# A change to a kernel

A Trainium2 kernel in Tile. Each change is traced through the code before it is run; then its result is given, and at the end why.

## The inputs

From the reference program:

~~~python
D_MODEL = 1024
BATCH = 1
SEQ = 512
DEPTH = 2
HEAD_DIM = 64
N_SLOTS = 8
DILATED_GROUPS = ((128, 1), (512, 4), (2048, 16))
N_GROUPS = len(DILATED_GROUPS)
HALF_SPAN = 64
BLK = 64
ATT_WIDTH = N_SLOTS * HEAD_DIM
QKV_WIDTH = N_GROUPS * 3 * ATT_WIDTH
ALIBI_MAX = 8.0
POOL_WINDOWS = (2, 4, 8, 16)
POOL_GROUP = 128
POOL_WIDTH = len(POOL_WINDOWS) * POOL_GROUP
IN_WIDTH = QKV_WIDTH + POOL_WIDTH + 2 * D_MODEL
D_FF = -(-8 * D_MODEL // (3 * 256)) * 256
ALPHA = (2 * DEPTH) ** 0.25
BETA = (8 * DEPTH) ** -0.25
LN_EPS = 1e-5
N_MOD = 6
kernel_name = "hybrid_dilated_attn_pool_deepnorm_adaln"
_drawn_inputs = setup_inputs
def setup_inputs(seed: int = 0) -> dict:
    key = jax.random.key(seed)
    ks = jax.random.split(key, 20)
    f32 = jnp.float32
    nrm = lambda k, shape, s: jax.random.normal(k, shape, f32) * s
    L = DEPTH
    return {
        "x": nrm(ks[0], (BATCH, SEQ, D_MODEL), 1.0),
        "c": nrm(ks[1], (BATCH, D_MODEL), 1.0),
        "w_ada": nrm(ks[2], (L, D_MODEL, N_MOD * D_MODEL), 0.2 * D_MODEL ** -0.5),
        "b_ada": nrm(ks[3], (L, N_MOD * D_MODEL), 0.01),
        "w_in": nrm(ks[4], (L, D_MODEL, IN_WIDTH), D_MODEL ** -0.5),
        "w_pool_mix": nrm(ks[5], (L, len(POOL_WINDOWS), POOL_GROUP, POOL_GROUP), POOL_GROUP ** -0.5),
        "pool_scale": 1.0 + nrm(ks[6], (L, POOL_WIDTH), 0.1),
        "w_att_out": nrm(ks[7], (L, ATT_WIDTH, D_MODEL), ATT_WIDTH ** -0.5),
        "w_pool_out": nrm(ks[8], (L, POOL_WIDTH, D_MODEL), POOL_WIDTH ** -0.5),
        "w_o": nrm(ks[9], (L, D_MODEL, D_MODEL), BETA * D_MODEL ** -0.5),
        "ln1_g": 1.0 + nrm(ks[10], (L, D_MODEL), 0.05),
        "ln1_b": nrm(ks[11], (L, D_MODEL), 0.02),
        "w_ffn_in": nrm(ks[12], (L, D_MODEL, 2 * D_FF), D_MODEL ** -0.5),
        "w_ffn_out": nrm(ks[13], (L, D_FF, D_MODEL), BETA * D_FF ** -0.5),
        "ln2_g": 1.0 + nrm(ks[14], (L, D_MODEL), 0.05),
        "ln2_b": nrm(ks[15], (L, D_MODEL), 0.02),
    }
def setup_inputs(seed=0):
    import zlib
    import numpy as np
    out = dict(_drawn_inputs(seed))
    spreads = {}
    factors = {'b_ada': 6.908}
    for name, (base, spread) in spreads.items():
        noise = np.random.default_rng([zlib.crc32(name.encode()), seed]).standard_normal(out[name].shape)
        drawn = base * np.exp(spread * noise) if base else spread * noise
        out[name] = __import__('jax').numpy.asarray(drawn.astype(out[name].dtype))
    for name, factor in factors.items():
        out[name] = (out[name] * factor).astype(out[name].dtype)
    return out
~~~

## The kernel

This version passes the check below.

~~~python
import math
from contextlib import ExitStack
import numpy as np
import concourse.bacc as bacc
import concourse.bass as bass
import concourse.tile as tile
from concourse import mybir
from concourse._compat import with_exitstack
from concourse.bass_utils import run_bass_kernel_spmd
F32 = mybir.dt.float32
F32R = mybir.dt.float32r
AF = mybir.ActivationFunctionType
ALU = mybir.AluOpType
D = 1024
S = 512
L = 2
HD = 64
NH = 8
NG = 3
RATES = (1, 4, 16)
SPAN = 64
ATT = NH * HD
WINDOWS = (2, 4, 8, 16)
DFF = 2816
P = 128
KD = D // P
KF = DFF // P
NT = S // P
ALPHA = (2 * L) ** 0.25
EPS = 1e-5
NEG = -1e30
NRES = 5
NW = 8
def slope(g, h):
    return 2.0 ** (-8.0 * (8 * g + h + 1) / 24.0)
class Net:
    def __init__(self, ctx, tc, a):
        self.tc = tc
        self.nc = tc.nc
        self.a = a
        pool = lambda name, bufs, **k: ctx.enter_context(tc.tile_pool(name=name, bufs=bufs, **k))
        self.cst = pool("cst", 1)
        self.sb = pool("sb", 1)
        self.ps = pool("ps", 1, space=bass.MemoryType.PSUM)
        self.dr = pool("dr", 1, space=bass.MemoryType.DRAM)
        self.n = 0
        self.plan = self.chunks()
        self.raws, self.ready = {}, {}
        self.pos = 0
        self.attn, self.ada, self.later = [], [], []
    def chunks(self):
        a, out = self.a, []
        res = lambda k: "w" if k < 4 else "g"
        for l in range(L):
            out += [(a["w_in"][l, k], res(k)) for k in range(KD)]
            out += [(a["w_in"][l, k], "w") for k in range(8, 12)]
            out += [(a["w_in"][l, k], "w") for k in range(36, 40)]
            out += [(a["w_in"][l, k], "w") for k in range(12, 36)]
            for m in range(8):
                if m % 2 == 0:
                    out.append((a["w_pool_out"][l, m // 2], "w"))
                out.append((a["w_in"][l, 48 + m], "w"))
            out += [(a["w_in"][l, 40 + m], "w") for m in range(8)]
            out += [(a["w_att_out"][l, m], "w") for m in range(4)]
            out += [(a["w_o"][l, k], res(k)) for k in range(KD)]
            out += [(a["w_ffn_in"][l, m], "w") for m in range(2 * KF)]
            out += [(a["w_ffn_out"][l, k], res(k - KF + NRES) if k >= KF - NRES else "w") for k in range(KF)]
        return out
    def prefetch(self, loads, splits):
        n = len(self.plan)
        for i in range(min(n, self.pos + loads)):
            if i not in self.raws and i not in self.ready:
                self.raws[i] = self.chunk(self.plan[i][0])
        for i in range(min(n, self.pos + splits)):
            if i not in self.ready:
                raw = self.raws.pop(i)
                if self.plan[i][1] == "w":
                    hi, lo = (self.t("w", [P, D], F32R, NW) for _ in range(2))
                else:
                    hi, lo = self.g([P, D], F32R), self.g([P, D], F32R)
                self.split(hi, lo, raw)
                self.ready[i] = (hi, lo)
    def weights(self, loads=4, splits=3):
        self.prefetch(max(loads, 1), max(splits, 1))
        w = self.ready[self.pos]
        self.ready[self.pos] = True
        self.pos += 1
        return w
    def defer(self, n, fn):
        self.later.append([n, fn])
    def slot(self):
        due, keep = [], []
        for e in self.later:
            e[0] -= 1
            (due if e[0] <= 0 else keep).append(e)
        self.later = keep
        for e in due:
            e[1]()
        self.attn = [g for g in self.attn if next(g, True) is None]
        while self.ada:
            if next(self.ada[0], True) is None:
                break
            self.ada.pop(0)
    def drain(self):
        while self.later or self.attn or self.ada:
            self.slot()
    def name(self, s):
        self.n += 1
        return f"{s}_{self.n}"
    def t(self, tag, shape, dt, bufs):
        return self.sb.tile(shape, dt, tag=tag, name=self.name(tag), bufs=bufs)
    def g(self, shape=(P, 2, S), dt=F32):
        return self.t("g", list(shape), dt, 25)
    def bank(self, tag="mm"):
        return self.ps.tile([P, S], F32, tag=tag, name=self.name(tag), bufs={"mm": 4, "s": 2, "pt": 2}[tag])
    def consts(self):
        nc, a = self.nc, self.a
        self.ident = self.cst.tile([P, P], F32, name="ident")
        self.ones = self.cst.tile([P, P], F32, name="ones")
        self.eps = self.cst.tile([P, 1], F32, name="eps")
        self.silc = self.cst.tile([P, KD], F32, name="silc")
        self.tab = self.cst.tile([P, 4, 256], F32, name="tab")
        self.qsc = self.cst.tile([P, 8], F32, name="qsc")
        self.edge = self.cst.tile([P, 4, 2, 8], F32, name="edge")
        self.bcol = self.cst.tile([P, L, 32], F32, name="bcol")
        self.pcol = self.cst.tile([P, L, 4], F32, name="pcol")
        self.mod = self.cst.tile([P, L, 32], F32, name="modc")
        nc.gpsimd.memset(self.ones, 1.0)
        nc.gpsimd.memset(self.eps, EPS)
        nc.scalar.dma_start(out=self.silc, in_=a["c"])
        nc.scalar.dma_start(out=self.ident, in_=a["k_ident"])
        nc.scalar.dma_start(out=self.bcol, in_=a["b_col"])
        nc.scalar.activation(self.silc, self.silc, AF.Silu)
        nc.vector.tensor_scalar(self.bcol.rearrange("p l (k e) -> p l k e", e=2)[:, :, :, 1], self.bcol.rearrange("p l (k e) -> p l k e", e=2)[:, :, :, 1], 1.0, None, op0=ALU.add)
    def more_consts(self):
        nc, a = self.nc, self.a
        nc.gpsimd.dma_start(out=self.qsc, in_=a["k_qsc"])
        nc.gpsimd.dma_start(out=self.tab, in_=a["k_tab"])
        nc.gpsimd.dma_start(out=self.edge, in_=a["k_edge"])
        nc.gpsimd.dma_start(out=self.pcol, in_=a["p_col"])
    def chunk(self, src):
        raw = self.t("raw", [P, D], F32, 4)
        self.nc.sync.dma_start(out=raw, in_=src)
        return raw
    def split(self, dst_hi, dst_lo, src):
        self.nc.scalar.copy(dst_hi, src)
        self.nc.vector.tensor_sub(dst_lo, src, dst_hi.bitcast(F32))
    def ada_acc(self, l, grp, ahead=True):
        nc = self.nc
        acc = self.t("acc", [P, 256], F32, 4)
        for c in range(2):
            raw = self.chunk(self.a["w_ada"][l, 2 * grp + c])
            if ahead:
                yield
            for kk in range(4):
                w, s = raw[:, kk * 256 : kk * 256 + 256], self.silc[:, 4 * c + kk : 4 * c + kk + 1]
                if c == 0 and kk == 0:
                    nc.vector.tensor_scalar(acc, w, s, None, op0=ALU.mult)
                else:
                    nc.vector.scalar_tensor_tensor(acc, w, s, acc, op0=ALU.mult, op1=ALU.add)
        if ahead:
            yield
        return acc
    def ada_cols(self, l, grp, ahead=True, tag="pt"):
        nc = self.nc
        acc = yield from self.ada_acc(l, grp, ahead)
        pb = self.bank(tag)
        for j in range(2):
            nc.tensor.matmul(pb[:, j : j + 1], lhsT=acc[:, j * P : j * P + P], rhs=self.ones[:, 0:1], start=True, stop=True)
        c = slice(2 * grp, 2 * grp + 2)
        self.last = nc.vector.tensor_add(self.mod[:, l, c], pb[:, 0:2], self.bcol[:, l, c])
    def mod_cols(self, l, which):
        for k in range(KD):
            yield from self.ada_cols(l, 8 * which + k)
    def mod_row(self, l, which, out):
        nc = self.nc
        row = self.g([P, D])
        out.append(row)
        nc.gpsimd.dma_start(out=row, in_=self.a["b_row"][l, which : which + 1, :].broadcast_to([P, D]))
        for q in range(4):
            acc = yield from self.ada_acc(l, 16 + 4 * which + q)
            pb = self.bank("pt")
            nc.tensor.matmul(pb[:, 0:256], lhsT=self.ones, rhs=acc, start=True, stop=True)
            r = row[:, q * 256 : q * 256 + 256]
            self.last = nc.vector.scalar_tensor_tensor(r, pb[:, 0:256], 1.0, r, op0=ALU.add, op1=ALU.add)
    def after(self, inst):
        info = mybir.DependencyInfo(mybir.DependencyClass.NoSync, mybir.DependencyReason.DATA)
        self.tc.add_manual_dep(inst.ins, self.last.ins.name, info, reason="banks")
    def mm3(self, out, whi, wlo, xhi, xlo, first, last):
        mm = self.nc.tensor.matmul
        mm(out, lhsT=whi, rhs=xhi, start=first, stop=False)
        mm(out, lhsT=whi, rhs=xlo, start=False, stop=False)
        mm(out, lhsT=wlo, rhs=xhi, start=False, stop=last)
    def proj(self, out, w, x, ks, woff=0, cols=slice(None)):
        hi, lo = w
        for i, k in enumerate(ks):
            o = woff + i * P
            xk = x(k)
            self.mm3(out[:, cols], hi[:, o : o + P], lo[:, o : o + P], xk[:, 0, cols], xk[:, 1, cols], i == 0, i == len(ks) - 1)
    def rstd(self, ss):
        nc = self.nc
        r = self.t("rs", [P, 1], F32, 4)
        ve = self.t("ve", [P, 1], F32, 4)
        tmp = self.t("nt", [P, 1], F32, 4)
        nc.scalar.activation(r, ss, AF.Sqrt, bias=self.eps, scale=1.0 / D)
        nc.vector.tensor_scalar(ve, ss, 1.0 / D, EPS, op0=ALU.mult, op1=ALU.add)
        nc.vector.reciprocal(r, r)
        nc.vector.scalar_tensor_tensor(tmp, r, ve, r, op0=ALU.mult, op1=ALU.mult)
        nc.vector.tensor_scalar(tmp, tmp, -0.5, 1.5, op0=ALU.mult, op1=ALU.add)
        nc.vector.tensor_mul(r, r, tmp)
        return r
    def stats(self, x, sm, junk):
        nc = self.nc
        nm = self.t("nm", [P, 1], F32, 4)
        ss = self.t("ss", [P, 1], F32, 4)
        nc.vector.tensor_scalar(nm, sm, -1.0 / D, None, op0=ALU.mult)
        nc.scalar.activation(junk, x, AF.Square, bias=nm, scale=1.0, accum_out=ss)
        return nm, self.rstd(ss)
    def norm0(self, x, sm):
        nc = self.nc
        hn = self.g([P, D])
        nm, r = self.stats(x, sm, hn)
        nc.vector.tensor_mul(nm, nm, r)
        nc.scalar.activation(hn, x, AF.Identity, bias=nm, scale=r)
        return hn
    def new_h(self):
        self.hA = [self.t("h", [P, 4, 2, S], F32R, 2) for _ in range(2)]
    def h(self, k):
        return self.hA[k // 4][:, k % 4]
    def h_from(self, hn, t, l, which):
        nc = self.nc
        for b in range(2):
            pb = self.bank("pt" if b else "s")
            for i in range(4):
                k = 4 * b + i
                nc.tensor.transpose(pb[:, i * P : i * P + P], hn[:, k * P : k * P + P], self.ident)
            tmp = self.t("q0", [P, 4, P], F32, 2)
            for i in range(4):
                m = 16 * which + 2 * (4 * b + i)
                sh, sc = self.mod[:, l, m : m + 1], self.mod[:, l, m + 1 : m + 2]
                src = pb[:, i * P : i * P + P]
                if b == 0:
                    nc.vector.tensor_scalar(tmp[:, i, :], src, sc, sh, op0=ALU.mult, op1=ALU.add)
                else:
                    nc.scalar.activation(tmp[:, i, :], src, AF.Identity, bias=sh, scale=sc)
            hh = self.hA[b]
            self.split(hh[:, :, 0, t * P : t * P + P], hh[:, :, 1, t * P : t * P + P], tmp)
    def first_h(self):
        nc = self.nc
        xin = self.a["x"].rearrange("(i r) d -> r i d", r=NT)
        hnT = [self.g([P, 2, S]) for _ in range(4)]
        for t in range(NT):
            x = self.g([P, D])
            nc.sync.dma_start(out=x, in_=xin[t])
            hn = self.g([P, D])
            sm = self.t("sm", [P, 1], F32, 4)
            nc.scalar.activation(hn, x, AF.Identity, accum_out=sm)
            nm, r = self.stats(x, sm, hn)
            nc.vector.tensor_scalar(hn, x, nm, r, op0=ALU.add, op1=ALU.mult)
            for b in range(2):
                pb = self.bank("pt" if b else "s")
                for i in range(4):
                    k = 4 * b + i
                    nc.tensor.transpose(pb[:, i * P : i * P + P], hn[:, k * P : k * P + P], self.ident)
                for i in range(2):
                    o = hnT[2 * b + i][:, :, t * P : t * P + P]
                    s = pb[:, i * 2 * P : (i + 1) * 2 * P].rearrange("p (a n) -> p a n", a=2)
                    if i == 0:
                        nc.vector.tensor_copy(o, s)
                    else:
                        nc.scalar.copy(o, s)
        return hnT
    def first_h_tile(self, hnT, k):
        nc = self.nc
        hh = self.h(k)
        src = hnT[k // 2][:, k % 2, :]
        nc.vector.tensor_scalar(src, src, self.mod[:, 0, 2 * k + 1 : 2 * k + 2], self.mod[:, 0, 2 * k : 2 * k + 1], op0=ALU.mult, op1=ALU.add)
        self.split(hh[:, 0, :], hh[:, 1, :], src)
    def values(self, l, hnT, pend):
        nc = self.nc
        self.vb = [self.g([P, 2, S]) for _ in range(NT)]
        w, pv = {}, {}
        def part(k, p, g):
            hh, tk, c = self.h(k), slice(p * P, p * P + P), slice(g * S, g * S + S)
            mm = nc.tensor.matmul
            mm(pv[p, g], lhsT=hh[:, 0, tk], rhs=w[k][0][:, c], start=k == 0, stop=False)
            mm(pv[p, g], lhsT=hh[:, 0, tk], rhs=w[k][1][:, c], start=False, stop=False)
            mm(pv[p, g], lhsT=hh[:, 1, tk], rhs=w[k][0][:, c], start=False, stop=k == KD - 1)
        def done(p, g):
            if (p + g) % 2:
                nc.vector.tensor_copy(self.vb[p][:, g, :], pv[p, g])
            else:
                nc.scalar.copy(self.vb[p][:, g, :], pv[p, g])
        if hnT is not None:
            first = [(p, g) for g in range(2) for p in range(NT)][:7]
            for (p, g), tag in zip(first, ["mm"] * 4 + ["s"] * 2 + ["pt"]):
                pv[p, g] = self.bank(tag)
            for k in range(KD):
                for _ in self.ada_cols(0, k, False):
                    pass
                self.first_h_tile(hnT, k)
                w[k] = self.weights(1, 1)
                for p, g in first:
                    part(k, p, g)
            for p, g in first:
                done(p, g)
            rest = [(3, 1)]
        else:
            for k in range(KD):
                w[k] = self.weights(1, 1)
            rest = [(p, g) for p in range(NT) for g in range(2)]
        for p, g in rest:
            pv[p, g] = self.bank()
            for k in range(KD):
                part(k, p, g)
            if g and pend:
                pend.pop(0)()
            done(p, g)
        self.vs = [self.g([P, 2, S]) for _ in range(3)]
        def shifted(j, vp):
            for b, tag in enumerate(("s", "pt")):
                sh = range(4) if b == 0 else range(4, 5)
                pt = self.bank(tag)
                for i, s in enumerate(sh):
                    nc.tensor.transpose(pt[:, i * P : i * P + P], vp[:, s].rearrange("d p i -> d (p i)"), self.ident)
                for i, s in enumerate(sh):
                    o = self.vs[s // 2][:, s % 2, j * P : j * P + P]
                    if i % 2:
                        nc.scalar.copy(o, pt[:, i * P : i * P + P])
                    else:
                        nc.vector.tensor_copy(o, pt[:, i * P : i * P + P])
        for j in range(4):
            self.slot()
            pb = self.bank()
            self.proj(pb, self.weights(), self.h, range(KD))
            self.defer(2, lambda j=j, vp=self.padded(pb): shifted(j, vp))
    def padded(self, pb):
        nc = self.nc
        vp = self.t("kp", [P, 5, 4, 32], F32, 2)
        src = pb.rearrange("d (p i) -> d p i", p=4)
        nc.gpsimd.memset(vp[:, 0, :, 0:16], 0.0)
        nc.gpsimd.memset(vp[:, 4, :, 16:32], 0.0)
        for p in range(4):
            mid = src[:, p, 16:112].rearrange("d (s i) -> d s i", s=3)
            if p % 2:
                nc.scalar.copy(vp[:, 1:4, p], mid)
            else:
                nc.vector.tensor_copy(vp[:, 1:4, p], mid)
        nc.scalar.copy(vp[:, 0, :, 16:32], src[:, :, 0:16])
        nc.vector.tensor_copy(vp[:, 4, :, 0:16], src[:, :, 112:128])
        return vp
    def qk(self, l, j):
        nc = self.nc
        out = {}
        qk1 = self.g([P, 2, S])
        qk2 = self.g([P, 2, S])
        dst = {"q0": self.t("q0", [P, S], F32, 2), "q1": qk1[:, 0], "k1": qk1[:, 1], "q2": qk2[:, 0], "k2": qk2[:, 1]}
        for i, nm in enumerate(("q0", "k0", "q1", "k1", "q2", "k2")):
            self.slot()
            pb = self.bank()
            self.proj(pb, self.weights(), self.h, range(KD))
            if nm == "k0":
                out[nm] = self.padded(pb)
            else:
                out[nm] = dst[nm]
                if nm[0] == "q":
                    c = j if nm == "q0" else 4 + j
                    o, i = dst[nm], pb
                    if nm == "q0":
                        o = o.rearrange("d (t p i) -> d p t i", t=4, p=4)
                        i = i.rearrange("d (p t i) -> d p t i", p=4, t=4)
                    nc.scalar.activation(o, i, AF.Copy, scale=self.qsc[:, c : c + 1])
                else:
                    nc.vector.tensor_copy(dst[nm], pb)
        return out
    def attention(self, j, x, res):
        nc = self.nc
        st = self.t("st", [P, 2, 4, 2, 2], F32, 2)
        sta = self.t("sta", [P, 4, 2, 2], F32, 2)
        pr, ptr, pvs = {}, {}, {}
        def scores(blk):
            s, tt = divmod(blk, 2)
            pr[blk] = self.g([P, 2, 2, 256])
            sc = [self.bank("s") for _ in range(2)]
            for ti in range(2):
                t = 2 * tt + ti
                for h in range(2):
                    hs = slice(64 * h, 64 * h + 64)
                    o = sc[h][:, ti * 256 : ti * 256 + 256]
                    tk = slice(t * P, t * P + P)
                    if s == 0:
                        k = x["k0"][hs, t : t + 2].rearrange("d b p i -> d (b p i)")
                        nc.tensor.matmul(o, lhsT=x["q0"][hs, tk], rhs=k, start=True, stop=True)
                    else:
                        nc.tensor.matmul(o[:, 0:P], lhsT=x["q1"][hs, tk], rhs=x["k1"][hs, tk], start=True, stop=True)
                        nc.tensor.matmul(o[:, P : 2 * P], lhsT=x["q2"][hs, tk], rhs=x["k2"][hs, tk], start=True, stop=True)
            for ti in range(2):
                t = 2 * tt + ti
                for h in range(2):
                    if s == 0:
                        tb, acc = (0 if t == 0 else 2 if t == 3 else 1), sta[:, t, h]
                    else:
                        tb, acc = 3, st[:, 1, t, h]
                    o = pr[blk][:, h, ti]
                    nc.vector.tensor_tensor_reduce(
                        out=o, in0=sc[h][:, ti * 256 : ti * 256 + 256], in1=self.tab[:, tb], op0=ALU.add, op1=ALU.min,
                        scale=-slope(s, 2 * j + h), scalar=3e38, accum_out=acc[:, 0:1],
                    )
                    nc.scalar.activation(o, o, AF.Exp, bias=acc[:, 0:1], scale=-1.0, accum_out=acc[:, 1:2])
        def transposes(blk):
            ptr[blk] = self.g([P, 2, S])
            for h in range(2):
                pt = self.bank("pt")
                for ti in range(2):
                    for b in range(2):
                        c = (2 * ti + b) * P
                        nc.tensor.transpose(pt[:, c : c + P], pr[blk][:, h, ti, b * P : b * P + P], self.ident)
                if h:
                    nc.vector.tensor_copy(ptr[blk][:, h], pt)
                else:
                    nc.scalar.copy(ptr[blk][:, h], pt)
        def values(blk):
            s, tt = divmod(blk, 2)
            if tt == 0:
                pvs[s] = self.bank()
            pv = pvs[s]
            for ti in range(2):
                t = 2 * tt + ti
                for b in range(2):
                    for h in range(2):
                        hd = (2 * j + h) * HD
                        c = (2 * ti + b) * P
                        rhs = ptr[blk][:, h, c : c + P]
                        if s == 0:
                            o = pv[64 * h : 64 * h + 64].rearrange("d (p i) -> d p i", p=4)[:, :, 32 * t : 32 * t + 32]
                            rhs = rhs.rearrange("k (p i) -> k p i", p=4)
                            v = self.vs[(t + b) // 2][:, (t + b) % 2, hd : hd + HD]
                        else:
                            o = pv[64 * h : 64 * h + 64, t * P : t * P + P]
                            v = self.vb[t][:, b, hd : hd + HD]
                        nc.tensor.matmul(o, lhsT=v, rhs=rhs, start=b == 0, stop=b == 1)
        def exchange():
            d1 = self.dr.tile([4, 4, 32, 4], F32, tag="d1", name=self.name("d1"), bufs=2)
            sv = sta.rearrange("q t h e -> q t (h e)")
            for p in range(4):
                nc.gpsimd.dma_start(out=d1[p].rearrange("t i e -> i t e"), in_=sv[32 * p : 32 * p + 32])
            nc.gpsimd.dma_start(out=st[:, 0].rearrange("q p h e -> q p (h e)"), in_=d1.rearrange("p t i e -> (t i) p e"))
        wt = self.t("wt", [P, 2, 2, 4], F32, 2)
        def weigh():
            nmn = self.t("nmn", [P, 4, 2], F32, 2)
            es = self.t("es", [P, 2, 2, 4], F32, 2)
            z = self.t("z1", [P, 2, 4], F32, 2)
            nc.vector.tensor_tensor(nmn, st[:, 0, :, :, 0], st[:, 1, :, :, 0], op=ALU.min)
            for s in range(2):
                nc.vector.tensor_sub(wt[:, s], nmn.rearrange("q p h -> q h p"), st[:, s, :, :, 0].rearrange("q p h -> q h p"))
            nc.scalar.activation(wt, wt, AF.Exp)
            for s in range(2):
                nc.vector.tensor_mul(es[:, s], wt[:, s], st[:, s, :, :, 1].rearrange("q p h -> q h p"))
            nc.vector.tensor_add(z, es[:, 0], es[:, 1])
            nc.vector.reciprocal(z, z)
            for s in range(2):
                nc.vector.tensor_mul(wt[:, s], wt[:, s], z)
        def spread():
            pt = self.bank("pt")
            nc.tensor.transpose(pt[0:16, 0:P], wt.rearrange("q s h p -> q (s h p)"), self.ident)
            wr = self.t("wr", [16, P], F32, 2)
            nc.vector.tensor_copy(wr, pt[0:16, 0:P])
            d2 = self.dr.tile([2, 2, S], F32, tag="d2", name=self.name("d2"), bufs=2)
            nc.gpsimd.dma_start(out=d2.rearrange("s h (p i) -> (s h p) i", p=4), in_=wr)
            wb = self.g([P, 2, S])
            for h in range(2):
                nc.gpsimd.dma_start(out=wb[64 * h : 64 * h + 64], in_=d2[:, h][None].broadcast_to([64, 2, S]))
            return wb
        def combine(wb):
            for s in range(2):
                nc.vector.tensor_mul(wb[:, s], pvs[s], wb[:, s])
            nc.vector.tensor_add(wb[:, 0], wb[:, 0], wb[:, 1])
            at = self.g([P, 2, S], F32R)
            self.split(at[:, 0], at[:, 1], wb[:, 0])
            res.append(at)
        for i in range(4):
            scores(i)
            if i >= 1:
                transposes(i - 1)
            if i == 2:
                exchange()
            if i >= 2:
                values(i - 2)
            yield
        transposes(3)
        values(2)
        weigh()
        yield
        values(3)
        wb = spread()
        yield
        yield
        combine(wb)
    def pooling(self, l, res):
        nc = self.nc
        mix = self.t("q0", [P, 4, P], F32, 2)
        nc.gpsimd.dma_start(out=mix, in_=self.a["w_mix"][l])
        mw = self.g([P, 2, 4, P], F32R)
        self.split(mw[:, 0], mw[:, 1], mix)
        def mixed(g, pp):
            pm = self.bank()
            self.mm3(pm, mw[:, 0, g], mw[:, 1, g], pp[:, 0], pp[:, 1], True, True)
            po = self.g([P, 2, S], F32R)
            sc = self.pcol[:, l, g : g + 1]
            nc.scalar.activation(po[:, 0], pm, AF.Copy, scale=sc)
            nc.vector.scalar_tensor_tensor(po[:, 1], pm, sc, po[:, 0].bitcast(F32), op0=ALU.mult, op1=ALU.subtract)
            res.append(po)
        for g, win in enumerate(WINDOWS):
            self.slot()
            pb = self.bank()
            self.proj(pb, self.weights(), self.h, range(KD))
            E = S + 16
            u = self.g([P, D])
            nc.gpsimd.memset(u[:, 0:8], 0.0)
            nc.gpsimd.memset(u[:, 8 + S : E], 0.0)
            nc.vector.tensor_copy(u[:, 8 : 8 + S].rearrange("c (i p) -> c p i", p=4), pb.rearrange("c (p i) -> c p i", p=4))
            cur = self.g([P, D])
            nc.vector.tensor_add(cur[:, 1:E], u[:, 0 : E - 1], u[:, 1:E])
            lo, hi, sft = 1, E, 1
            for i in range(g):
                nb = self.g([P, D])
                lo, hi = lo + sft, hi - sft
                nc.vector.tensor_add(nb[:, lo:hi], cur[:, lo - sft : hi - sft], cur[:, lo + sft : hi + sft])
                cur = nb
                sft *= 2
            for i in range(2):
                o = cur[:, 8:16] if i == 0 else cur[:, S : S + 8]
                nc.vector.tensor_mul(o, o, self.edge[:, g, i])
            v = u[:, 8 : 8 + S]
            nc.vector.scalar_tensor_tensor(v, cur[:, 8 : 8 + S], 1.0 / win, v, op0=ALU.mult, op1=ALU.subtract)
            pp = self.g([P, 2, S], F32R)
            nat = v.rearrange("c (i p) -> c p i", p=4)
            cls = lambda z: z.rearrange("c (p i) -> c p i", p=4)
            nc.scalar.copy(cls(pp[:, 0]), nat)
            nc.vector.tensor_sub(cls(pp[:, 1]), nat, cls(pp[:, 0].bitcast(F32)))
            self.defer(3, lambda g=g, pp=pp: mixed(g, pp))
    def gates(self, l, pooled):
        nc = self.nc
        ty = []
        for m in range(8):
            self.slot()
            if m % 2 == 0:
                wp = self.weights()
                tm = self.g([P, 2, S])
                ty += [tm[:, 0], tm[:, 1]]
            pg = self.bank()
            self.proj(pg, self.weights(), self.h, range(KD))
            nc.scalar.activation(ty[m], pg, AF.Sigmoid)
            py = self.bank()
            self.proj(py, wp, lambda k: pooled[k], range(4), woff=(m % 2) * S)
            nc.vector.tensor_mul(ty[m], ty[m], py)
        return ty
    def merge(self, l, att, ty):
        nc = self.nc
        sg = []
        for m in range(8):
            self.slot()
            if m % 2 == 0:
                tm = self.g([P, 2, S])
                sg += [tm[:, 0], tm[:, 1]]
            pg = self.bank()
            self.proj(pg, self.weights(), self.h, range(KD))
            nc.scalar.activation(sg[m], pg, AF.Sigmoid)
        self.drain()
        out = []
        for m in range(8):
            if m % 2 == 0:
                wa = self.weights()
            py = self.bank()
            self.proj(py, wa, lambda k: att[k], range(4), woff=(m % 2) * S)
            nc.vector.tensor_mul(sg[m], sg[m], py)
            nc.vector.tensor_add(sg[m], sg[m], ty[m])
            mg = self.g([P, 2, S], F32R)
            self.split(mg[:, 0], mg[:, 1], sg[m])
            out.append(mg)
        return out
    def tail(self, src, nres, rows, xsrc, xdst, nxt, lag):
        nc = self.nc
        K = len(src)
        tags = ("s", "s", "pt", "pt", "mm", "mm", "mm", "mm")
        acc = [[self.bank(tags[2 * t + hf]) for hf in range(2)] for t in range(NT)]
        def gemm(t, k, w, hfs=(0, 1)):
            hi, lo = w
            tk = slice(t * P, t * P + P)
            mm = nc.tensor.matmul
            for part, ws in ((0, (hi, lo)), (1, (hi,))):
                for wi, wx in enumerate(ws):
                    for hf in hfs:
                        i = mm(acc[t][hf], lhsT=src[k][:, part, tk], rhs=wx[:, hf * S : hf * S + S],
                               start=k == 0 and part == 0 and wi == 0, stop=k == K - 1 and part == 1)
                        if k == 0 and part == 0 and wi == 0:
                            self.after(i)
        for k in range(K - nres):
            w = self.weights()
            for t in range(NT):
                gemm(t, k, w)
        G, g, b = rows()
        res = {k: self.weights(1, 1) for k in range(K - nres, K)}
        pend = []
        for t in range(NT):
            x = self.g([P, D])
            nc.gpsimd.dma_start(out=x, in_=xsrc(t))
            z = self.g([P, D])
            sm = self.t("sm", [P, 1], F32, 4)
            for k in range(K - nres, K):
                gemm(t, k, res[k])
            if t >= lag and pend:
                pend.pop(0)()
            for hf in range(2):
                c = slice(hf * S, hf * S + S)
                nc.vector.tensor_mul(z[:, c], acc[t][hf], G[:, c])
            nc.vector.scalar_tensor_tensor(z, x, ALPHA, z, op0=ALU.mult, op1=ALU.add, accum_out=sm)
            hn = self.g([P, D])
            nm, r = self.stats(z, sm, hn)
            sm2 = self.t("sm", [P, 1], F32, 4)
            nc.vector.scalar_tensor_tensor(z, z, nm, g, op0=ALU.add, op1=ALU.mult)
            nc.vector.scalar_tensor_tensor(z, z, r, b, op0=ALU.mult, op1=ALU.add, accum_out=sm2)
            nc.gpsimd.dma_start(out=xdst(t), in_=z)
            if nxt is not None:
                hn = self.norm0(z, sm2)
                pend.append(lambda hn=hn, t=t: self.h_from(hn, t, *nxt))
        return pend
    def rows(self, l, i):
        nc = self.nc
        g = self.g([P, D])
        b = self.g([P, D])
        nc.gpsimd.dma_start(out=g, in_=self.a[f"ln{i}_g"][l : l + 1, :].broadcast_to([P, D]))
        nc.gpsimd.dma_start(out=b, in_=self.a[f"ln{i}_b"][l : l + 1, :].broadcast_to([P, D]))
        return g, b
    def ffn_in(self, l, pend, nbr):
        nc = self.nc
        gt = [None] * KF
        def fin(m, pa, pb):
            tmp = self.g([P, 2, S])
            nc.scalar.activation(tmp[:, 0], pa, AF.Silu)
            nc.vector.tensor_mul(tmp[:, 1], tmp[:, 0], pb)
            gt[m] = self.g([P, 2, S], F32R)
            self.split(gt[m][:, 0], gt[m][:, 1], tmp[:, 1])
        br = []
        for i in range(2 * nbr):
            w = self.weights(2, 1)
            pb = self.bank()
            br.append((w, pb))
            self.proj(pb, w, self.h, range(KD), cols=slice(0, 256))
            if i % 2 and pend:
                pend.pop(0)()
        for i in range(2 * nbr):
            self.proj(br[i][1], br[i][0], self.h, range(KD), cols=slice(256, 512))
            if i % 2:
                fin(i // 2, br[i - 1][1], br[i][1])
        for m in range(nbr, KF):
            pq = []
            for i in range(2):
                self.slot()
                pb = self.bank()
                self.proj(pb, self.weights(), self.h, range(KD))
                pq.append(pb)
            fin(m, *pq)
        return gt
    def run(self):
        a = self.a
        self.consts()
        xs = [self.dr.tile([NT, P, D], F32, name=f"xs{i}") for i in range(3)]
        xin = a["x"].rearrange("(i r) d -> r i d", r=NT)
        xout = a["out"].rearrange("(i r) d -> r i d", r=NT)
        xsrc = [lambda t: xin[t]] + [lambda t, s=s: s[t] for s in xs]
        xdst = [lambda t, s=s: s[t] for s in xs] + [lambda t: xout[t]]
        hnT = self.first_h()
        self.new_h()
        pend = []
        for l in range(L):
            self.values(l, hnT if l == 0 else None, pend)
            if l == 0:
                self.more_consts()
            self.ada.append(self.mod_cols(l, 1))
            pooled, att, G1, G2 = [], [], [], []
            self.pooling(l, pooled)
            for j in range(4):
                x = self.qk(l, j)
                self.attn.append(self.attention(j, x, att))
            self.ada.append(self.mod_row(l, 0, G1))
            ty = self.gates(l, pooled)
            merged = self.merge(l, att, ty)
            self.new_h()
            pend = self.tail(merged, KD, lambda: (G1[0], *self.rows(l, 1)), xsrc[2 * l], xdst[2 * l], (l, 1), 1)
            if l + 1 < L:
                self.ada.append(self.mod_cols(l + 1, 0))
            self.ada.append(self.mod_row(l, 1, G2))
            gt = self.ffn_in(l, pend, 2)
            self.drain()
            if l + 1 < L:
                self.new_h()
            pend = self.tail(gt, NRES, lambda: (G2[0], *self.rows(l, 2)), xsrc[2 * l + 1], xdst[2 * l + 1],
                             (l + 1, 0) if l + 1 < L else None, 2)
@with_exitstack
def encoder(ctx: ExitStack, tc: tile.TileContext, a):
    Net(ctx, tc, a).run()
def constants():
    ident = np.eye(P, dtype=np.float32)
    tab = np.zeros((4, P, 256), np.float32)
    row, col = np.arange(P)[:, None], np.arange(256)[None, :]
    qp, qi = row // 32, row % 32
    kb, kp, ki = col // 128, (col % 128) // 32, col % 32
    for v, t in enumerate((0, 1, 3)):
        qt = 128 * t + 4 * qi + qp
        kt = 128 * t - 64 + 128 * kb + 4 * ki + kp
        d = np.abs(kt - qt)
        ok = (d <= SPAN) & (kt >= 0) & (kt < S)
        tab[v] = np.where(ok, -d, NEG)
    d = np.abs(col % 128 - row)
    r21 = slope(2, 0) / slope(1, 0)
    tab[3] = np.where(col < 128, np.where(d <= SPAN, -4.0 * d, NEG), np.where(d % 4 == 0, -4.0 * r21 * d, NEG))
    qsc = np.zeros((P, 8), np.float32)
    for s in range(2):
        for j in range(4):
            for h in range(2):
                qsc[64 * h : 64 * h + 64, 4 * s + j] = HD**-0.5 / slope(s, 2 * j + h)
    edge = np.ones((4, 2, 8), np.float32)
    t = np.arange(S)
    for g, w in enumerate(WINDOWS):
        cnt = np.clip(t + w // 2, 0, S) - np.clip(t - w // 2, 0, S)
        edge[g, 0], edge[g, 1] = w / cnt[:8], w / cnt[-8:]
    c = np.ascontiguousarray
    return {
        "k_ident": ident,
        "k_tab": c(tab.transpose(1, 0, 2)),
        "k_qsc": qsc,
        "k_edge": c(np.broadcast_to(edge, (P, 4, 2, 8))),
    }
def layout(i):
    c = np.ascontiguousarray
    i = {k: np.asarray(v) for k, v in i.items()}
    w_in = i["w_in"]
    tile_m = lambda w: w.reshape(L, KD, P, -1, P).transpose(0, 3, 2, 1, 4).reshape(L, -1, P, D)
    qkv = w_in[:, :, : 9 * ATT].reshape(L, D, NG, 3, 4, P)
    v12 = qkv[:, :, 1:, 2].reshape(L, KD, P, 2 * ATT)
    v0 = tile_m(c(qkv[:, :, 0, 2]).reshape(L, D, ATT))
    qk = tile_m(c(qkv[:, :, :, :2].transpose(0, 1, 4, 2, 3, 5)).reshape(L, D, 24 * P))
    rest = tile_m(w_in[:, :, 9 * ATT :])
    out_w = lambda w: w.reshape(L, 4, P, 4, 2, P).transpose(0, 3, 2, 4, 1, 5).reshape(L, 4, P, D)
    f = i["w_ffn_in"].reshape(L, D, 2, KF, P).transpose(0, 1, 3, 2, 4).reshape(L, D, 2 * DFF)
    ada = i["w_ada"].reshape(L, 2, 4, P, 6, KD, P)
    cols = ada[:, :, :, :, [0, 1, 3, 4]].reshape(L, 2, 4, P, 2, 2, KD, P).transpose(0, 4, 6, 1, 3, 2, 5, 7)
    gate = ada[:, :, :, :, [2, 5]].reshape(L, 2, 4, P, 2, 4, 256).transpose(0, 4, 5, 1, 3, 2, 6)
    ada = np.concatenate([cols.reshape(L, 32, P, D), gate.reshape(L, 16, P, D)], axis=1)
    b_ada = i["b_ada"].reshape(L, 6, D)
    b_col = b_ada[:, [0, 1, 3, 4]].reshape(L, 2, 2, KD, P).transpose(4, 0, 1, 3, 2).reshape(P, L, 32)
    return {
        "x": c(i["x"].reshape(S, D)),
        "c": c(i["c"].reshape(KD, P).T),
        "w_ada": c(ada),
        "b_col": c(b_col),
        "b_row": c(b_ada[:, [2, 5]]),
        "w_in": c(np.concatenate([v12, v0, qk, rest], axis=1)),
        "w_mix": c(i["w_pool_mix"].transpose(0, 2, 1, 3)),
        "p_col": c(i["pool_scale"].reshape(L, 4, P).transpose(2, 0, 1)),
        "w_att_out": c(out_w(i["w_att_out"])),
        "w_pool_out": c(out_w(i["w_pool_out"])),
        "w_o": c(i["w_o"].reshape(L, KD, P, D)),
        "ln1_g": c(i["ln1_g"]),
        "ln1_b": c(i["ln1_b"]),
        "w_ffn_in": c(tile_m(f)),
        "w_ffn_out": c(i["w_ffn_out"].reshape(L, KF, P, D)),
        "ln2_g": c(i["ln2_g"]),
        "ln2_b": c(i["ln2_b"]),
        **constants(),
    }
def kernel(**inputs):
    arrays = layout(inputs)
    nc = bacc.Bacc("TRN2", target_bir_lowering=False, num_devices=1)
    a = {}
    for n, v in arrays.items():
        a[n] = nc.dram_tensor(n, v.shape, mybir.dt.from_np(v.dtype), kind="ExternalInput").ap()
    a["out"] = nc.dram_tensor("out", (S, D), F32, kind="ExternalOutput").ap()
    with tile.TileContext(nc) as tc:
        encoder(tc, a)
    r = run_bass_kernel_spmd(nc, [arrays], core_ids=[0])
    return r.results[0]["out"].reshape(1, S, D)
~~~

## The check

Each version is built for the chip and then run in the instruction-level simulator with its race detector on. The run must end, and the outputs must be finite and agree with the reference within bounds. A version can fail by a data race, a semaphore race, a deadlock, NaN or inf, wrong values, a read of memory that it has not written, or a refusal by the build. The simulator fills memory that was never written with NaN and refuses most reads of bytes that still belong to an earlier tile. Tile gives a tile its slot at its first write; tiles of one tag take their slots in the order in which the code first writes them, while other ready work may be reordered; a deadlock over slots is found when the kernel is built.

## Change 1, to the kernel above

~~~diff
--- before.py
+++ after.py
@@ -168,7 +168,7 @@
         for j in range(2):
             nc.tensor.matmul(pb[:, j : j + 1], lhsT=acc[:, j * P : j * P + P], rhs=self.ones[:, 0:1], start=True, stop=True)
         c = slice(2 * grp, 2 * grp + 2)
-        self.last = nc.vector.tensor_add(self.mod[:, l, c], pb[:, 0:2], self.bcol[:, l, c])
+        nc.vector.tensor_add(self.mod[:, l, c], pb[:, 0:2], self.bcol[:, l, c])
     def mod_cols(self, l, which):
         for k in range(KD):
             yield from self.ada_cols(l, 8 * which + k)
@@ -182,10 +182,7 @@
             pb = self.bank("pt")
             nc.tensor.matmul(pb[:, 0:256], lhsT=self.ones, rhs=acc, start=True, stop=True)
             r = row[:, q * 256 : q * 256 + 256]
-            self.last = nc.vector.scalar_tensor_tensor(r, pb[:, 0:256], 1.0, r, op0=ALU.add, op1=ALU.add)
-    def after(self, inst):
-        info = mybir.DependencyInfo(mybir.DependencyClass.NoSync, mybir.DependencyReason.DATA)
-        self.tc.add_manual_dep(inst.ins, self.last.ins.name, info, reason="banks")
+            nc.vector.scalar_tensor_tensor(r, pb[:, 0:256], 1.0, r, op0=ALU.add, op1=ALU.add)
     def mm3(self, out, whi, wlo, xhi, xlo, first, last):
         mm = self.nc.tensor.matmul
         mm(out, lhsT=whi, rhs=xhi, start=first, stop=False)
@@ -230,7 +227,7 @@
     def h_from(self, hn, t, l, which):
         nc = self.nc
         for b in range(2):
-            pb = self.bank("pt" if b else "s")
+            pb = self.bank("s")
             for i in range(4):
                 k = 4 * b + i
                 nc.tensor.transpose(pb[:, i * P : i * P + P], hn[:, k * P : k * P + P], self.ident)
@@ -591,10 +588,8 @@
             for part, ws in ((0, (hi, lo)), (1, (hi,))):
                 for wi, wx in enumerate(ws):
                     for hf in hfs:
-                        i = mm(acc[t][hf], lhsT=src[k][:, part, tk], rhs=wx[:, hf * S : hf * S + S],
+                        mm(acc[t][hf], lhsT=src[k][:, part, tk], rhs=wx[:, hf * S : hf * S + S],
                                start=k == 0 and part == 0 and wi == 0, stop=k == K - 1 and part == 1)
-                        if k == 0 and part == 0 and wi == 0:
-                            self.after(i)
         for k in range(K - nres):
             w = self.weights()
             for t in range(NT):
@@ -699,7 +694,8 @@
                              (l + 1, 0) if l + 1 < L else None, 2)
 @with_exitstack
 def encoder(ctx: ExitStack, tc: tile.TileContext, a):
-    Net(ctx, tc, a).run()
+    with tc.manual_schedule():
+        Net(ctx, tc, a).run()
 def constants():
     ident = np.eye(P, dtype=np.float32)
     tab = np.zeros((4, P, 256), np.float32)
~~~

### Trace

1. The diff, in order.
 - `ada_cols`: `self.last =` is dropped. The add from a `pt` bank into `self.mod` stays.
 - `mod_row`: `self.last =` is dropped, and `after` is deleted.
 - `h_from`: both halves take `self.bank("s")`; before, b=1 took `pt`. Tag `s` has 2 banks.
 - `gemm`: the matmul result is unnamed and the NoSync edge is gone. Banks, operands and flags are unchanged.
 - `encoder`: the body runs inside `tc.manual_schedule()`. Its definition is not printed. The name suggests that instructions keep code order, with waits still generated.

2. Do removed names have readers left? `self.last` was read only in `after`, and `after` was called only in `gemm`. None remain.

3. Which ordering went with the edge? It placed the first matmul of each of the 8 `acc` banks behind the last modulation read of a `pt` bank. `merge` calls `self.drain()` before the first tail, and `run` calls it after `ffn_in`. All ada work is therefore traced before either tail. The edge was NoSync and carried no data wait.

4. Banks in the first tail (lag 1). `acc[0]` = s,s; `acc[1]` = pt,pt; `acc[2]`, `acc[3]` = mm. At t=1, gemm(1) comes first, then `pend.pop(0)()`, then the multiply that reads `acc[1]`. With the old `pt` for b=1, the transpose would need a bank whose last read stands later on VectorE, behind VectorE work of `h_from` itself. With `s`, both banks were last read by the t=0 multiplies, which are traced earlier. At t=2 and t=3 each `s` bank is freed by its previous `h_from` copies. One entry is left over; `ffn_in` runs it at i=1, beside mm banks only.

5. Second tail (lag 2): t=2 runs `h_from(0)` and t=3 runs `h_from(1)`. Two remain, popped in `values` at (0,1) and (1,1). Are h columns read before they are written? (0,0), (0,1), (1,0), (1,1) read token tiles 0 and 1. `h_from(2)` and `h_from(3)` are both traced before (2,0). In `ffn_in`, columns 0:256 are read first, and columns 256:512 after the pop at i=1. Closed.

6. PSUM elsewhere, in code order. Layer 0 `values`: 4 mm, 2 s, 1 pt held, plus one pt for ada = 8. Attention j takes mm at steps 2 and 4 and frees both at step 7. Attention j+1 starts when j is at step 6, so its step 2 comes after that release. `gates` adds `pg` and `py`: 2+2 = 4 mm. `scores` holds two `s` inside one call; `transposes`, `spread` and ada each use `pt` briefly. `ffn_in` holds 4 mm at i=0..3, then `fin` frees pairs.

7. Tag `w`, 8 slots. `weights()` splits three chunks = 6 tiles. `gates` also holds `wp`: at m=0 chunks a..a+3 = 8; at m=1 a, a+2, a+3, a+4 = 8, since a+1 is finished. The first tail holds w_o 0..3 = 8, and 4..7 are `g`. The four chunks of `ffn_in` = 8, consumed before the next split. Fits exactly.

8. Tag `g`, 25 slots. Layer 0 values: 4 hnT + 4 vb + 8 weight tiles = 16. Around gates m=2: vb and vs 7, pooled 4, x 2, att 3, pr and ptr about 4, G1 1, ty 2 = 23. First tail: 8 merged, 8 weights, G/g/b 3, x, z and one pending hn = 22. End of `ffn_in`: 22 gt, G2 and a tmp = 24. Second tail starts with 22+1, and 17 gt are finished before `rows()`. No excess.

9. Tags `h`, `q0`, `kp`. The `new_h` tiles that replace old ones are first written in a tail, after the last projection from the old ones. q0 and k0 of head pair j are last read in step 1 of its attention, at slot 1 of the next `qk`; k0 of j+1 is written after that, and q0 has two slots. Deferred `vp` tiles peak at 2. Closed.

10. Tag `raw`, 4 slots. Steady state: raws pos+2 and pos+3, plus one ada raw = 3. After layer 0 values the jump from (1,1) to (4,3) loads 4 raws with no ada active = 4. In `ffn_in`, after i=3 `weights(2,1)` leaves chunk 4 loaded. At m=2, `slot()` makes ada load a raw and yield. Then `weights()` loads 5, 6, 7 before any split: ada, 4, 5, 6, 7 = 5 tiles against 4 slots.

11. Does step 10 hang? All raw loads sit on the sync queue through `self.nc.sync.dma_start`. Load 7 needs one release. The splits of 4, 5 and 6 are on ScalarE and VectorE, have their data loaded, and find `w` slots freed by the second `br` loop. Nothing on those queues before the split of 4 waits on load 7. If order is kept per engine, the load waits and then proceeds. If slots are handed out along one global order, load 7 would be stuck at build time. The printed lines do not decide between these; the engines having separate instruction streams favours the first reading.

12. Could fixed order produce a race? The waits come from tracked accesses, and the manual edge was not one of them. The Trainium skill's PSUM page asks for guards by bank; `s` reuse is an ordinary tile release from VectorE or ScalarE reads to TensorE writes. Each transpose group writes disjoint columns and does not accumulate. Values are unchanged.

13. Weighing. No arithmetic, shape or operand changes, and the removed edge was NoSync and carried no data wait. The riskiest new access is the second `s` bank in `h_from` during a tail, closed by the multiplies of `acc[0]` traced before the pop. The remaining risk is slot exhaustion on `raw` at m=2 of `ffn_in`, harmful only under a global-order allocator. A pass is forecast, with deadlock as the alternative.

Verdict before the run: it passes the check (chance of passing: 70 in 100).

### Result

The version passed the check.

## Why change 1 passed

A near version deadlocked:

~~~text
DeadlockException: Deadlock detected!
Tile raw_752_4289 (needed by I-4290, InstDMACopy from kernel.py::143) is waiting for a slot of tag 'raw' of pool 'sb' (bufs=4); all of that tag's slots are held by raw_735_4170, raw_736_4172, raw_740_4203, raw_748_4258.
Tile pt_680_3895 (needed by I-3896, InstMatmult from kernel.py::233) is waiting for a slot of tag 'pt' of pool 'ps' (bufs=2); all of that tag's slots are held by pt_634_3698, pt_635_3699.
If the tiles on a line above must be live at the same time, raise bufs= for their tag or give some of them another tag.
  line 776, in kernel: with tile.TileContext(nc) as tc:
~~~

From that version to this one:

~~~diff
--- before.py
+++ after.py
@@ -228,5 +228,5 @@
         nc = self.nc
         for b in range(2):
-            pb = self.bank("pt" if b else "s")
+            pb = self.bank("s")
             for i in range(4):
                 k = 4 * b + i
~~~

The build accepts the version because, in code order, `h_from` asks only for banks whose last reads come earlier. In the first tail (lag 1), the trip t=1 runs `gemm`, then `pend.pop(0)()`, and only then `nc.vector.tensor_mul(z[:, c], acc[t][hf], G[:, c])`. At the pop, both `s` banks of `acc[0]` have been read by the t=0 multiplies. `pb = self.bank("s")` reuses exactly those two.

The near version takes `pt` for b=1. The message shows the transpose's tile `pt_680_3895` waiting while `pt_634_3698` and `pt_635_3699` hold the tag. By their consecutive names these are the two banks of `acc[1]`. Their release needs the t=1 multiplies, which stand on VectorE behind the `tensor_sub` of that `h_from`, and that subtraction needs the transpose. The cycle is closed.

The `raw` line follows from this. Counting names from `raw_735`, the waiting `raw_752` is the fifth `w_ffn_in` load, and the splits that would free slots queue behind the stuck `h_from`.

The original kernel had the same `pt` line. Without `manual_schedule()`, the scheduler could place the independent multiplies first. The deciding rule comes from the message and the code: under this schedule, where all of a tag's slots are held, the release that the next user waits for must not stand on its engine behind work that needs that user.

On a chip. No chip run of this version is shown, and a pass in the simulator leaves that open.

The trace in hindsight. Step 4 decided it: it placed the pop between `gemm` and the multiply that reads `acc[1]`, and named the VectorE work that closes the cycle with `pt`. Step 11 rested on a guess about `manual_schedule()`, whose body is not printed. Step 10's count of five `raw` tiles against 4 slots stands, and the pass settles that this excess does not block the build: the fifth load can wait for the split of an earlier chunk. The passing version has that excess and is not harmed by it. The pass also settles for the simulator that dropping the `after` edge loses no needed order.

To carry over. When a kernel moves from a reordering schedule to manual order, check each bank taken inside a deferred call: where all of its tag's slots are held, the read that frees one must not stand on its engine behind the call's own work that needs that bank.
